# A change to a kernel

A Trainium2 kernel in raw Bass. Each change is traced through the code before it is run; then its result is given, and at the end why.

## The inputs

From the reference program:

~~~python
D_MODEL = 1024
BATCH = 1
SEQ = 512
DEPTH = 2
GRID_W = 64
CTX_LEN = 256
N_EVEN = (DEPTH + 1) // 2
N_ODD = DEPTH // 2
MLA_HEADS = 8
MLA_Q_RANK = 384
MLA_KV_RANK = 256
MLA_NOPE = 64
MLA_ROPE = 32
MLA_V = 64
MLA_QK = MLA_NOPE + MLA_ROPE
GQA_HEADS = 8
GQA_KV_HEADS = 2
GQA_DIM = 64
EVEN_SPLITS = (MLA_Q_RANK, MLA_KV_RANK, MLA_ROPE, GQA_HEADS * GQA_DIM,
               GQA_KV_HEADS * GQA_DIM, GQA_KV_HEADS * GQA_DIM)
EVEN_IN = sum(EVEN_SPLITS)
EVEN_MIX = MLA_HEADS * MLA_V + GQA_HEADS * GQA_DIM
MLSTM_HEADS = 8
MLSTM_QK = 64
MLSTM_V = 128
MLSTM_CONV = 3
MLSTM_CHUNK = 64
ODD_SPLITS = (2 * MLSTM_HEADS * MLSTM_QK, MLSTM_HEADS * MLSTM_V, MLSTM_HEADS * MLSTM_V, 4 * MLSTM_HEADS)
ODD_IN = sum(ODD_SPLITS)
D_FF = 2816
FFN_CONV = 3
Q_BLOCK = 128
ROPE_THETA = 10000.0
EPS = 1e-6
HEAD_DIM = 64
ATTN_HEADS = 8
KV_HEADS = 2
Q_PER_KV = ATTN_HEADS // KV_HEADS
ATTN_WIDTH = ATTN_HEADS * HEAD_DIM
KV_WIDTH = KV_HEADS * HEAD_DIM
WINDOW = 128
BLOCK = 128
def setup_inputs(seed=0):
    out = dict(first_inputs(seed))
    for name, value in second_inputs(seed + 1).items():
        if name != "x":
            out[name + "_2"] = value
    return out
def setup_inputs(seed=0):
    import zlib
    import numpy as np
    out = dict(_drawn_inputs(seed))
    spreads = {}
    factors = {'norm1_g': 4.199,
     'norm2_g': 2.668,
     'ffn_conv_b': 8.0,
     'mla_qa_g': 8.0,
     'mla_w_qb': 2.957,
     'mla_kva_g': 8.0,
     'mla_q_g': 8.0,
     'mla_k_g': 8.0,
     'gqa_q_g': 8.0,
     'gqa_k_g': 8.0,
     'ml_conv_b': 40.434,
     'ml_out_g': 6.998,
     'b_mod_2': 3.332,
     'g_post_2': 8.046,
     'sink_2': 24.367,
     'conv_b_2': 8.0}
    for name, (base, spread) in spreads.items():
        noise = np.random.default_rng([zlib.crc32(name.encode()), seed]).standard_normal(out[name].shape)
        drawn = base * np.exp(spread * noise) if base else spread * noise
        out[name] = __import__('jax').numpy.asarray(drawn.astype(out[name].dtype))
    for name, factor in factors.items():
        out[name] = (out[name] * factor).astype(out[name].dtype)
    return out
~~~

## The kernel

This version passes the check below. Parts that the changes do not touch are left out, as marked.

~~~python
from contextlib import ExitStack
import numpy as np
import concourse.bass as bass
from concourse import mybir
F32 = mybir.dt.float32
F32R = mybir.dt.float32r
ALU = mybir.AluOpType
AF = mybir.ActivationFunctionType
AX = mybir.AxisListType.X
P = 128
D = 1024
KD = D // P
CTX, LAT = 256, 512
TOK = CTX + LAT
HEADS = 8
# ... lines 16 to 35 left out
NO_PRODUCT = ("ada", "mod", "modsum")
# ... lines 37 to 76 left out
def mixed(main, extra, per=1, every=1, ahead=False):
# ... lines 78 to 206 left out
def numbered():
    ph = plan()
    for a, p in zip(ph, ph[1:]):
        if p[0] == "norm" and a[0] == "jobs":
            last = a[1][0:KD] if p[1]["id"] == "a1" else [j for j in a[1] if j.kind not in NO_PRODUCT][-KD:]
# ... lines 212 to 214 left out
        before = [b for b in ph[0:ph.index(a)] if b[0] != "reload"]
# ... lines 216 to 260 left out
    def wait_ge(self, sem, value):
        if value > self.seen.get(id(sem), 0):
            self.eng.wait_ge(sem, value)
            self.seen[id(sem)] = value
    def own(self):
        return self.steps.sems[self.name], self.count
    def mark(self, *key):
        self.count += 1
        self.also(*key)
        return self.steps.sems[self.name], 1
    def also(self, *key):
        if key:
            self.steps.at[key] = (self.name, self.count)
def build_program(nc, dram, step):
# ... lines 275 to 310 left out
    NE = sb("NE", [P, 4, 64], rest + 0.6875)
# ... lines 312 to 343 left out
    HX = sb("HX", [P, KD, LAT], 40)
    QA = sb("QA", [P, 4, 2, LAT], 56)
    LQ = sb("LQ", [P, 4, LAT], 104)
    LK = sb("LK", [P, 4, TOK], 112)
    MV = sb("MV", [P, 6, HEADS, P + 1], 124)
# ... lines 349 to 351 left out
    CST = sb("CST", [P, 4, 4, 2, P + 1], 173)
    MBAND = sb("MBAND", [P, 3, P], 189.25, F32R)
    GRR = sb("GRR", [P, 2, TOK], 164.25, F32R)
    XR = sb("XR", [P, KD, TOK], 0, F32R)
    PICKL = sb("PICKL", [P, P], 172.375, F32R)[:, :]
    MAXR, FALLR, PICK = GRR[:, 0, CTX:TOK], GRR[:, 1, CTX:TOK], GRR[:, 0, 0:P]
# ... lines 358 to 379 left out
    pairs = [ctx.enter_context(nc.psum_tensor(f"pair{i}", [P, D], F32)) for i in range(3)]
# ... lines 381 to 384 left out
    step.sems = {n: sem(n) for n in ("pe_done", "act_done", "dve_done", "pool_done")}
# ... lines 386 to 406 left out
    def mv_bank(half, t, pair):
        first = [(2, 0), (2, LAT), ("side0", 0), ("side1", 0)]
        own = [(pair, 0), (pair, LAT)]
        bank, c = (first + own if half == 0 else own + first)[t]
        return bank, ({"side0": side[0], "side1": side[1]}.get(bank) if bank in ("side0", "side1") else pairs[bank])[:, c:c + LAT]
# ... lines 412 to 425 left out
    def attn_pairs(which):
        pairs_of, made = [], []
        def pair(**kw):
# ... lines 429 to 432 left out
            if kw["L"] == CTX and kw["sink"] is None and kw["r"]:
                one = pairs_of.pop()
                kw = dict(one, both=True, last=kw["out"], q=list(zip(one["q"], kw["q"])), at=sum(x["both"] for x in pairs_of) % 2 * LAT)
# ... lines 436 to 489 left out
    def attn_turned(c):
        return (pairs[2][:, 0:LAT], pairs[2][:, LAT:D], side[1][:, :])[c % 3]
# ... lines 492 to 506 left out
    def ln_exp(act, dst, src, dim, key):
        n = dst.shape[0]
        act.wait_ge(*act.own())
        nc.scalar.activation(dst, src, AF.Ln, bias=EPSC[0:n, :], scale=1.0 / dim).then_inc(*act.mark(*(key + ("ln",))))
        act.wait_ge(*act.own())
        nc.scalar.activation(dst, dst, AF.Exp, scale=-0.5).then_inc(*act.mark(*(key)))
    def gate_row(h, d):
        return 64 * d + 4 * (h % 2) + h // 2
    def gate_col(h, d):
        return 8 * d + 4 * (h % 2) + h // 2
    WC = NE[:].rearrange("p a b -> p (a b)")[:, 0:96].rearrange("p (g t s) -> p g t s", g=8, s=2)
    GC = NE[:].rearrange("p a b -> p (a b)")[:, 96:160].rearrange("p (t r) -> p t r", r=16)
# ... lines 519 to 521 left out
        return ps.rearrange("p (t d x) -> p t d x", t=tiles, d=2)[:, :, :, 0:8]
    def fall(d):
        return HX[:, 6 + d, :]
    def key_weighted(i, d):
        return (X, HX)[i % 2][:, 0:6, 128 * d:128 * d + 128]
    def decay(h, d):
        return X[:, 4 * (h % 2) + 2 * d:4 * (h % 2) + 2 * d + 2, 0:CTX]
    def decay_tile(h, d, j):
        return X[:, 4 * (h % 2) + 2 * d + j // 2, j % 2 * P:j % 2 * P + P]
    def state_psum(d, t):
# ... lines 532 to 546 stand in the diff
        return (0, 1, 2) if d == 0 else (3, 2, 1)
    def fsin(f, s):
        return T[4][:, 384 * f + (0, 255)[s]:384 * f + (255, 382)[s]]
    def turned_halves(j):
        return T[4][:, 0:LAT] if j.src == "w_in_2" else RT_GQ[:, :]
    def norm_temp(q, s, k, a, b):
        t = (T[0], T[1], T[4], T[5])[k % 4]
        return t[:, LAT:TOK] if q["id"] == "s1" and s else t[:, a:b]
    def late_context(j):
        return j.more["at"] if j.kind == "qk" and j.src == "w_in_2" and j.layer == 1 and j.more["dst"] == "SQT" else None
    def fkey(l):
        return max(j.n for j in jobs if j.kind == "gc" and j.layer == l)
    def gate_columns_pe(pe, take, free, part):
        take(2)
        if part == 0:
# ... lines 562 to 565 left out
            free[2] = [("wread",)]
        else:
# ... lines 568 to 573 left out
            free[2] = [("neread",)]
    def mlstm_pe(pe, mm, take, free):
        for bank in (0, 1, 2, "side0", "side1"):
            take(bank)
# ... lines 578 to 581 left out
        def spread(out, i, d, rows):
            for s in range(2):
                r = gate_row(2 * i + s, d)
                ins = mm(out[64 * s:64 * s + 64, :], IDENT[:, r:r + 1].to_broadcast([P, 64]), rows, start=True, stop=True, tile_position=(0, 64 * s))
# ... lines 586 to 604 left out
        def states(i):
            if i:
                pe.wait_ge(*step("chain", i - 1))
                pe.wait_ge(*step("state0", i - 1))
            else:
                pe.wait_ge(*step("rbread"))
            for d in range(2):
                pe.wait_ge(*step("kw", i, d))
                for t in range(2):
                    for s in range(2):
                        mm(state_psum(d, 0)[64 * s:64 * s + 64, :], key_weighted(i, d)[:, t, 64 * s:64 * s + 64], MV[:, t, 2 * i + s, :],
                           start=t == 0, stop=t == 1, tile_position=(0, 64 * s))
                for n, j in enumerate(state_from(d)):
                    for s in range(2):
                        ins = mm(state_psum(d, 1 + n)[64 * s:64 * s + 64, :], key_weighted(i, d)[:, 2 + j, 64 * s:64 * s + 64], MV[:, 2 + j, 2 * i + s, :],
                                 start=True, stop=True, tile_position=(0, 64 * s))
                ins.then_inc(*pe.mark("mst", i, d))
        keys(0)
        falls(0, 0)
        keys(1)
        falls(0, 1)
        for i in range(4):
            states(i)
            if i + 2 < 4:
                keys(i + 2)
# ... lines 630 to 653 stand in the diff
                    ins = mm(score_psum(s)[:, j * P:j * P + P], LK[a:a + 64, i, CTX + j * P:CTX + j * P + P], LQ[a:a + 64, i, j * P:j * P + P],
# ... lines 655 to 679 stand in the diff
                pe.wait_ge(*step("chain", 3))
            else:
                pe.wait_ge(*step("hmul", h - 1))
            for j in range(4):
# ... lines 684 to 703 stand in the diff
        return (l, i) if i >= 0 else ((l - 1, FT + i) if l else (0, 0))
    def gate_rows_act(act, A):
        G, nM = GR[:, 0, :], GR[:, 1, :]
        act.wait_ge(*step("edges"))
        W = T[4]
        A(W[:, 0:CTX], G[:, 0:CTX], AF.Exp, bias=STAT[:, 8:9]).then_inc(*act.mark())
        for j in range(4):
            c = CTX + j * P
            A(W[:, c:c + P], G[:, c:c + P], AF.Exp, bias=STAT[:, 4 + j:5 + j]).then_inc(*act.mark())
        act.also("wrows")
        for j in range(4):
            A(AROW[:, j * P:j * P + P], nM[:, CTX + j * P:CTX + j * P + P], AF.Exp, bias=STAT[:, 12 + j:13 + j]).then_inc(*act.mark())
        A(AROW[:, LAT:LAT + 4], STAT[:, 16:20], AF.Exp).then_inc(*act.mark("arows"))
        A(T[0][:, CTX:TOK], T[0][:, CTX:TOK], AF.Exp).then_inc(*act.mark("nerows"))
    def mlstm_act(act, A):
        def falls(i, d):
            act.wait_ge(*step("ma", i, d))
            if i:
                act.wait_ge(*step("qa", i - 1, d))
            A(fall(d), side[0][:, :], AF.Copy, scale=1.0).then_inc(*act.mark("fallread", i, d))
        falls(0, 0)
        falls(0, 1)
        for i in range(4):
            for d in range(2):
                act.wait_ge(*step("mst", i, d))
                A(CST[:, i, state_from(d)[0], d, :], state_psum(d, 0), AF.Copy, scale=1.0).then_inc(*act.mark("state0", i, d))
            act.also("state0", i)
# ... lines 731 to 745 stand in the diff
                act.wait_ge(*step("mixed", h, j))
                A(LH[:, h, j * P:j * P + P], HX[:, h, j * P:j * P + P], AF.Square, accum_out=m[:, j:j + 1]).then_inc(*act.mark())
            act.wait_ge(*act.own())
            A(m, m, AF.Ln, bias=EPSC, scale=1.0 / P).then_inc(*act.mark())
            act.wait_ge(*act.own())
            A(m, m, AF.Exp, scale=-0.5).then_inc(*act.mark("hrstd", h))
            act.wait_ge(*act.own())
            for j in range(4):
                hx = HX[:, h, j * P:j * P + P]
                A(hx, hx, AF.Copy, scale=m[:, j:j + 1]).then_inc(*act.mark())
            act.also("hscaled", h)
        def high(h):
# ... lines 758 to 768 stand in the diff
        high(HEADS - 1)
    def gate_rows_dve(dve, V, part):
        TT, STT, TS = V.tensor_tensor, V.scalar_tensor_tensor, V.tensor_scalar
        F, S2, one, G, nM = T[0], T[1], T[4], GR[:, 0, :], GR[:, 1, :]
        M, mlat = T[0], nM[:, CTX:TOK]
        f, b = slice(0, 64), slice(64, 128)
        if part == 1:
            dve.wait_ge(*step("softplus"))
            dve.wait_ge(*step("mlsilu", 7))
            V.memset(one, 1.0).then_inc(*dve.mark())
            STT(F, nM, 0.0, T[5], ALU.min, ALU.subtract).then_inc(*dve.mark())
            dve.wait_ge(*dve.own())
            V.tensor_tensor_scan(S2[f, :], one[f, :], F[f, :], 0.0, ALU.mult, ALU.add).then_inc(*dve.mark())
        if part == 2:
            V.tensor_tensor_scan(S2[b, CTX - 1::-1], one[b, 0:CTX], F[b, CTX - 1::-1], 0.0, ALU.mult, ALU.add).then_inc(*dve.mark())
            dve.wait_ge(*dve.own())
            V.tensor_tensor_scan(S2[b, TOK - 1:CTX - 1:-1], one[b, 0:LAT], F[b, TOK - 1:CTX - 1:-1], S2[b, 0:1], ALU.mult, ALU.add).then_inc(*dve.mark())
# ... lines 786 to 793 left out
        if part == 4:
            dve.wait_ge(*dve.own())
            TS(nM, M, -1.0, None, ALU.mult).then_inc(*dve.mark())
            dve.wait_ge(*dve.own())
            TT(M[:, CTX:TOK], mlat, S2[:, CTX:TOK], ALU.subtract).then_inc(*dve.mark())
        if part == 5:
# ... lines 800 to 808 left out
            TS(STAT[:, 12:16], STAT[:, 0:4], -1.0, None, ALU.mult).then_inc(*dve.mark())
            TT(STAT[:, 16:20], STAT[:, 4:8], STAT[:, 0:4], ALU.subtract).then_inc(*dve.mark("edges"))
        if part == 6:
            V.memset(MV[:, :, :, P:P + 1], 1.0).then_inc(*dve.mark("vones"))
            V.tensor_copy(MBAND[:, 0, :], IDENT).then_inc(*dve.mark())
            V.tensor_copy(MBAND[:, 1:3, :], CONST[:, 4:6, :]).then_inc(*dve.mark("mband"))
    def gate_columns_dve(dve, V, part):
# ... lines 816 to 826 left out
        else:
            dve.wait_ge(*step("gcols"))
            V.tensor_copy(GC.rearrange("p t (d x) -> p t d x", d=2), gate_rows(pairs[2][:, 0:LAT], 4)).then_inc(*dve.mark())
            V.tensor_copy(NEC.rearrange("p t (d x) -> p t d x", d=2), gate_rows(pairs[2][:, LAT:D], 4)).then_inc(*dve.mark("neread"))
            dve.wait_ge(*step("wrows"))
            dve.wait_ge(*step("arows"))
            V.tensor_tensor(PICK, IDENT, ROTG, ALU.add).then_inc(*dve.mark())
            in_two_parts(MAXR, GR[:, 1, CTX:TOK], "maxparts")
            for d in range(2):
                for i in range(4):
                    r = gate_row(2 * i, d)
                    V.tensor_copy(PICKS[d][i].rearrange("p (s x) -> p s x", s=2), PICK[:, r:r + 5:4].unsqueeze(2).to_broadcast([P, 2, 64])).then_inc(*dve.mark("picks"))
            dve.wait_ge(*step("maxparts"))
            in_two_parts(FALLR, AROW[:, 0:LAT], "fallparts")
    def mlstm_dve(dve, V):
        TT, STT, TS = V.tensor_tensor, V.scalar_tensor_tensor, V.tensor_scalar
        dve.wait_ge(*step("rb"))
        V.tensor_copy(RB, side[1][:, 0:32]).then_inc(*dve.mark("rbread"))
        def weights(i):
# ... lines 846 to 848 left out
            for d in range(2):
                w = WC[:, 4 * d + i].unsqueeze(3).to_broadcast([P, 6, 2, 64])
                STT(key_weighted(i, d).rearrange("p t (s x) -> p t s x", s=2), pairs[i % 2][:, 0:TOK].rearrange("p (t s x) -> p t s x", t=6, s=2),
                    0.125, w, ALU.mult, ALU.mult).then_inc(*dve.mark("kw", i, d))
        def chain(i):
            dve.wait_ge(*step("rbread"))
            for n in range(3):
                for d in range(2):
                    j = state_from(d)[n]
                    to = j + 1 if d == 0 else j - 1
                    c = 8 * i + 4 * d + j
                    if n == 0:
                        dve.wait_ge(*step("state0", i, d))
                    else:
                        dve.wait_ge(*step("link", i, d, n - 1))
                    STT(CST[:, i, to, d, :], CST[:, i, j, d, :], RB[:, c:c + 1], state_psum(d, 1 + n), ALU.mult, ALU.add).then_inc(*dve.mark("link", i, d, n))
            dve.also("chain", i)
        weights(0)
        for i in range(4):
# ... lines 868 to 875 stand in the diff
        def mix(h):
# ... lines 877 to 886 stand in the diff
            c = gate_col(h, 0)
            TT(den, den, NEC[:, :, c:c + 9:8].rearrange("p j d -> p d j"), ALU.max).then_inc(*dve.mark())
            dve.wait_ge(*dve.own())
            V.reciprocal(rec, STAT[:, st:st + 8]).then_inc(*dve.mark())
# ... lines 891 to 901 stand in the diff
            dve.wait_ge(*step("mt", h))
            TT(LL[:, h, :], OS[:, h, :], LH[:, h, :].bitcast(F32), ALU.subtract).then_inc(*dve.mark("hmix", h))
# ... lines 904 to 917 stand in the diff
        low(HEADS - 1)
    @block.tensor
    def _(eng):
        pe = Engine(eng, "pe_done", step)
        free = {}
        uses = [0]
        mm = nc.tensor.matmul
        state = {"hready": [], "first": False, "columns": False, "low": False}
        def take(bank):
            for key in free.pop(bank, []):
                pe.wait_ge(*step(*key))
        def job(j, tokens=None, last=True, ks=None):
            if j.kind == "mod":
                return
            if j.kind == "modsum":
# ... lines 933 to 941 left out
                free["side1"] = [("arow",) + key]
# ... lines 943 to 948 left out
            if j.kind == "ada":
# ... lines 950 to 958 left out
                free["side1"] = [("arow", j.more["blk"], j.more["group"])]
# ... lines 960 to 985 left out
            if last:
                ins.then_inc(*pe.mark("mm", j.n))
                free[pr] = [("psum_read", j.n)]
        def values_by_tokens(j):
# ... lines 990 to 995 left out
            for t in range(6):
                bank, out = mv_bank(half, t, pair)
                if part == 0:
                    take(bank)
# ... lines 1000 to 1011 left out
            if part == 3:
                pe.also("mm", j.n)
                for t in range(6):
                    free[mv_bank(half, t, pair)[0]] = [("mv_out", half, 5)]
                if half == 0:
                    for bank in (2, "side0", "side1"):
                        free[bank] = []
            else:
                ins.then_inc(*pe.mark("mm", j.n))
        def ada_turn(j, bank):
            key = j.more["blk"], j.more["group"]
            take(bank)
# ... lines 1024 to 1027 left out
            free[bank] = [("mod",) + (key[0], 4 * key[1])]
        def mla(p):
            kv, ada, qs = mla_jobs(p)
            owed = []
            def adas(ns):
                while owed:
                    ada_turn(owed.pop(), "side0")
# ... lines 1035 to 1038 left out
            def tokens_first(j, at, t, width, first, last):
# ... lines 1040 to 1042 left out
                for c in range(0, width, 512):
# ... lines 1044 to 1047 left out
                    ins = mm(out, l, wh, start=False, stop=last)
# ... lines 1049 to 1061 left out
            for bank in (0, 1, 2, "side0"):
                take(bank)
# ... lines 1064 to 1067 left out
            for t in range(6):
# ... lines 1069 to 1072 left out
                ins = tokens_first(kv[0], 3, t, D, True, False)
                if t == 5:
                    ins.then_inc(*pe.mark("mm", kv[0].n))
                tokens_first(kv[1], 4, t, D, False, True).then_inc(*pe.mark("kv_made", t))
# ... lines 1077 to 1101 left out
            free[0], free[1] = [("q_read", 4)], [("q_read", 5)]
            free[2] = [("query_out", 5, c) for c in range(2)]
# ... lines 1104 to 1121 left out
        def sums_of(s, first, last, key):
            mm(sum_psum(s), ONES, first, start=True, stop=False)
            mm(sum_psum(s), ONES, last, start=False, stop=True).then_inc(*pe.mark(*key))
# ... lines 1125 to 1129 left out
        def low_sums(name, parts):
            sqs = low_squares[name]
            for k in range(len(sqs)):
                pe.wait_ge(*step("lsq", name, k))
                for c, out in parts:
                    ins = mm(out, ONES, sqs[k][:, c:c + out.shape[-1]], start=k == 0, stop=k == len(sqs) - 1, skip_group_check=True)
            ins.then_inc(*pe.mark("lss", name))
        def norm_sums(q, parts=(0, 1)):
# ... lines 1138 to 1145 left out
            free[2] = [("nrstd", q["id"], s, "ln") for s, a, b in lat_first(q["t0"]) if s in parts]
        for p in phases:
            if p[0] == "cvec":
                pe.wait_ge(consts_loaded, 16)
            elif p[0] == "jobs":
# ... lines 1151 to 1160 left out
                for stage, j in staged(js):
                    if stage == 0 and first and (j in held[0:-1] or j is between):
                        continue
                    elif stage == 0 and first and j is held[-1]:
                        for n in range(KD + lag):
                            for x, k in zip(held, (n, n, n - lag)):
                                if 0 <= k < KD:
                                    job(x, [(512, TOK), (CTX, 512)] if x in normed else None, last=k == KD - 1 and x not in normed, ks=[k])
# ... lines 1169 to 1172 left out
                    elif stage == 0 and j.kind == "addx" and j.src == "ffn_w_down" and j.more["col"] < 2:
                        job(j, ks=range(j.k - 1), last=False)
# ... lines 1175 to 1179 left out
                    elif stage == 0:
# ... lines 1181 to 1186 left out
                        if state["low"] and j.kind != "ada":
                            state["low"] = False
                            take(2)
                            take("side0")
                            low_sums("cq", [(0, pairs[2][:, 0:LAT]), (LAT, pairs[2][:, LAT:TOK])])
                            low_sums("ckv", [(0, side[0][:, :]), (LAT, pairs[2][:, TOK:D])])
# ... lines 1193 to 1240 left out
            elif p[0] == "attn":
# ... lines 1242 to 1253 left out
                def scores(p):
# ... lines 1255 to 1261 left out
                    last = [None, None]
# ... lines 1263 to 1269 left out
                    if w == "even" and not x["split"]:
                        pe.wait_ge(*step("query_out", (x["last"] if x["both"] else x["out"])[1], x["out"][0] // 2))
# ... lines 1272 to 1280 left out
                    elif x["split"]:
# ... lines 1282 to 1293 left out
                        for s in range(2):
                            last[s].then_inc(*pe.mark("s", w, p, s))
                    else:
                        for s in range(2):
# ... lines 1298 to 1300 left out
                            last[s].then_inc(*pe.mark("s", w, p, s))
# ... lines 1302 to 1309 left out
                            tiles = [2 * r + i for i in range(2) for r in range(2)] if x["both"] else range(a, b)
# ... lines 1311 to 1342 left out
                last = prs[-1]["c"][1][-1]
# ... lines 1344 to 1408 left out
    def _(eng):
        act = Engine(eng, "act_done", step)
        A = nc.scalar.activation
# ... lines 1412 to 1425 left out
        def epilogue(j, pr):
# ... lines 1427 to 1482 left out
            elif j.kind == "gate":
# ... lines 1484 to 1488 left out
                A(T[i % 2][:, 0:n], ps, AF.Identity, scale=par("ffn_w", (j.layer * 3 + 1) * FT + i), bias=par("ffn_b", j.layer * FT + i)).then_inc(*act.mark("cmid", j.n))
# ... lines 1490 to 1496 left out
            elif j.kind == "mlqk":
# ... lines 1498 to 1502 left out
                A(T[i % 2][:, 0:n], ps, AF.Identity, scale=par("ml_w", KD + i), bias=par("ml_b", i)).then_inc(*act.mark("cmid", j.n))
# ... lines 1504 to 1511 left out
                if i == 5:
                    act.wait_ge(*act.own())
                    A(T[5], T[5], AF.Exp, scale=-1.0).then_inc(*act.mark())
                    act.wait_ge(*act.own())
                    A(T[5], T[5], AF.Ln, bias=1.0).then_inc(*act.mark("softplus"))
# ... lines 1517 to 1523 left out
            elif j.kind == "gates":
# ... lines 1525 to 1527 left out
                A(GR[:, 1, :], rows, AF.Identity, bias=par("gate_f")).then_inc(*act.mark())
                A(GR[:, 0, :], rows, AF.Identity, bias=par("gate_i")).then_inc(*act.mark("psum_read", j.n))
# ... lines 1530 to 1560 left out
        def features_high(q, s, a, b, ks):
            t0 = q["t0"]
            for k in ks:
# ... lines 1564 to 1566 left out
                A(dst, t, AF.Identity, bias=modv(q["blk"], q["shift"] + k, s)).then_inc(*act.mark())
# ... lines 1568 to 1580 left out
        def mla(p):
            kv, ada, qs = mla_jobs(p)
            def root(dst, src, bias):
                A(dst, src, AF.Ln, bias=bias, scale=1.0 / 96).then_inc(*act.mark())
# ... lines 1585 to 1604 left out
            for t in range(6):
# ... lines 1606 to 1611 left out
                nc.scalar.copy(VM[:, t, :], pairs[t % 2][:, LAT:D]).then_inc(*act.mark("values", t))
# ... lines 1613 to 1641 left out
        def low_roots():
            act.wait_ge(*step("lss", "ckv"))
            for name, k, parts in (("cq", 3, [(0, TOK, pairs[2][:, 0:TOK])]),
                                   ("ckv", 2, [(0, LAT, side[0][:, :]), (LAT, TOK, pairs[2][:, TOK:D])])):
                for a, b, ps in parts:
                    A(low_root[name][:, a:b], ps, AF.Ln, bias=EPSC, scale=1.0 / (k * P)).then_inc(*act.mark("lrstd", name, "ln"))
            for name in ("cq", "ckv"):
                act.wait_ge(*step("lrstd", name, "ln"))
                A(low_root[name], low_root[name], AF.Exp, scale=-0.5).then_inc(*act.mark("lrstd", name))
# ... lines 1651 to 1671 left out
        for pi, p in enumerate(phases):
# ... lines 1673 to 1755 left out
            elif p[0] == "attn":
# ... lines 1757 to 1765 left out
                def exps(p, s):
# ... lines 1767 to 1770 left out
                    if x["both"]:
                        for r in range(2):
                            A(T[2 * (p % 2) + s][:, r * CTX:r * CTX + CTX], pairs[s][:, x["at"] + r * CTX:x["at"] + r * CTX + CTX], AF.Exp,
                              bias=attn_stat(x, s, 0)[:, r:r + 1], accum_out=attn_stat(x, s, 1)[:, r:r + 1]).then_inc(*act.mark("exp", w, p, s))
# ... lines 1775 to 1860 left out
    def _(eng):
        dve = Engine(eng, "dve_done", step)
        V = nc.vector
        TT, STT, TS = V.tensor_tensor, V.scalar_tensor_tensor, V.tensor_scalar
# ... lines 1865 to 1885 left out
        def sink_parts():
# ... lines 1887 to 1889 left out
            for n in range(2):
# ... lines 1891 to 1894 left out
                if n == 0:
                    TS(SINKF[:, 2, 0:2 * HEADS], SINKR[:, 0, 0:2 * HEADS].bitcast(F32), IDENT[:, 0:1], None, ALU.mult).then_inc(*dve.mark())
                dve.wait_ge(*dve.own())
            STT(SINKF[:, 3, 0:2 * HEADS], SINKR[:, 1, 0:2 * HEADS].bitcast(F32), IDENT[:, 1:2], SINKF[:, 2, 0:2 * HEADS], ALU.mult, ALU.add).then_inc(*dve.mark())
            dve.wait_ge(*dve.own())
            V.memset(SINKF[:, 3, 2 * HEADS:2 * HEADS + 2], 0.0).then_inc(*dve.mark())
            STT(SINKR[:, 3, 0:2 * HEADS], SINKF[:, 1, 0:2 * HEADS], IDENT[:, 2:3], SINKF[:, 3, 0:2 * HEADS], ALU.mult, ALU.add).then_inc(*dve.mark())
            dve.wait_ge(*dve.own())
            V.tensor_copy(SINKR[:, 3, 2 * HEADS:2 * HEADS + 2], SINKF[:, 3, 2 * HEADS:2 * HEADS + 2]).then_inc(*dve.mark("sinks"))
        def taps(dst, ps, t0, w0, w2, key):
            for a, b in conv_halves(t0):
                dve.wait_ge(*dve.own())
                STT(dst[:, a + 1:b], ps[:, a:b - 1], w0, dst[:, a + 1:b], ALU.mult, ALU.add).then_inc(*dve.mark())
                dve.wait_ge(*dve.own())
                STT(dst[:, a:b - 1], ps[:, a + 1:b], w2, dst[:, a:b - 1], ALU.mult, ALU.add).then_inc(*dve.mark())
            dve.also(*key)
        def epilogue(j, pr):
# ... lines 1912 to 1928 left out
            elif j.kind == "addx":
                dve.wait_ge(*step("mm", j.n))
                for s, a, b in lat_first(j.t0):
                    x = X[:, m["col"], j.t0 + a:j.t0 + b]
                    STT(x, pairs[pr][:, a:b], modv(m["blk"], m["gate"] + m["col"], s), x, ALU.mult, ALU.add).then_inc(*dve.mark("xcol", j.n, s))
# ... lines 1934 to 1939 left out
            elif j.kind == "cc":
# ... lines 1941 to 1947 left out
                TS(Y[:, i, 0:n], CV[:, i, 0:n], w[1], par("sc_b", l * 2 + i), ALU.mult, ALU.add).then_inc(*dve.mark())
# ... lines 1949 to 1958 left out
            elif j.kind == "yout":
# ... lines 1960 to 1963 left out
                elif i < KD - 1:
                    dve.wait_ge(*dve.own())
                    TT(T[2][:, 0:n], T[2][:, 0:n], T[i % 2][:, 0:n], ALU.add).then_inc(*dve.mark("pacc", j.layer, i))
        def accumulate(q, k):
# ... lines 1968 to 1971 left out
            if k:
                dve.wait_ge(*dve.own())
                TT(T[2][:, 0:n], T[2][:, 0:n], T[k % 2][:, 0:n], ALU.add).then_inc(*dve.mark("nacc", q["id"], k))
        def add_post(l, k, s, a, b):
            t0 = 0 if l == 0 else CTX
            x = X[:, k, t0 + a:t0 + b]
            STT(YB[:, k, a:b], YB[:, k, a:b], PAB[:, s, k:k + 1], T[3][:, a:b], ALU.mult, ALU.mult).then_inc(*dve.mark())
            dve.wait_ge(*dve.own())
            TT(x, x, YB[:, k, a:b], ALU.add).then_inc(*dve.mark("xfin", l, s, k))
        def mod_block(j):
# ... lines 1982 to 1993 left out
            for k in range(2):
                for v in range(2):
                    w, c, acc = MODW[:, j.b % 4, k, :], CVF[:, blk > 1, 2 * q + k, v:v + 1], ACC[:, g % 2, v, :]
                    if (q, k) == (0, 0):
                        TS(acc, w, c, None, ALU.mult).then_inc(*dve.mark("msum", j.b, k, v))
                    else:
                        dve.wait_ge(*step("msum", j.b if k else j.b - 1, 1 - k, v))
                        STT(acc, w, c, acc, ALU.mult, ALU.add).then_inc(*dve.mark("msum", j.b, k, v))
# ... lines 2002 to 2004 left out
        def feature(q, s, a, b, k):
            t0, t = q["t0"], norm_temp(q, s, k, a, b)
            dve.wait_ge(*dve.own())
            STT(t, X[:, k, t0 + a:t0 + b], AB[:, s, k:k + 1], T[3][:, a:b], ALU.mult, ALU.mult).then_inc(*dve.mark("nmul", q["id"], s, k))
        def feature_low(q, s, a, b, k):
            t0, t = q["t0"], norm_temp(q, s, k, a, b)
            dve.wait_ge(*step("nhi", q["id"], s, k))
            STT(HL[:, k, t0 + a:t0 + b], t, modv(q["blk"], q["shift"] + k, s), HH[:, k, t0 + a:t0 + b].bitcast(F32), ALU.add, ALU.subtract).then_inc(*dve.mark("hlo", q["id"], s, k))
        def low_feature(name, k):
# ... lines 2014 to 2016 left out
            STT(src[:, k, :], src[:, k, :], par(g, k), low_root[name], ALU.mult, ALU.mult).then_inc(*dve.mark())
# ... lines 2018 to 2021 left out
        def scale_stage(j):
            m = j.more
            if j.kind == "modsum":
# ... lines 2025 to 2028 left out
                for t in range(2):
                    got = pairs[2][:, t * P:t * P + P].rearrange("p (s h x) -> p h s x", s=2, h=2)[:, :, :, 0]
                    to = MOD[:, c:c + 8].rearrange("p (h t s) -> p h t s", h=2, t=2)[:, :, t, :]
                    TT(to, got, PAR[:, b + t:b + t + 3:2].unsqueeze(2).to_broadcast([P, 2, 2]), ALU.add).then_inc(*dve.mark())
# ... lines 2033 to 2035 left out
            if j.kind == "ada":
# ... lines 2037 to 2042 left out
                V.tensor_reduce(to, strips, AX, ALU.add).then_inc(*dve.mark())
                dve.wait_ge(*dve.own())
                TT(to, to, PAR[:, b + 4 * g:b + 4 * g + 4].unsqueeze(2).to_broadcast([P, 4, 2]), ALU.add).then_inc(*dve.mark())
# ... lines 2046 to 2055 left out
            if j.kind == "qk" and "norm" in m:
# ... lines 2057 to 2060 left out
                STT(ring_of[m["dst"]][0:j.m, m["at"], :], pairs[pr][0:j.m, 0:TOK], g, R[0:j.m, :], ALU.mult, ALU.mult).then_inc(*dve.mark("scaled", j.n))
                dve.also("psum_read", j.n)
        def rope_stage(j):
# ... lines 2064 to 2074 left out
            TT(x, x, t, ALU.add).then_inc(*dve.mark("roped", j.n))
        def rope_key():
# ... lines 2077 to 2089 left out
            V.tensor_reduce(KBIAS, KRT, AX, ALU.add).then_inc(*dve.mark())
            TT(KRG, KRG, gains("mk_r", 6), ALU.mult).then_inc(*dve.mark())
            dve.wait_ge(*dve.own())
            TS(KBIAS, KBIAS, 1.0 / 96, EPS, ALU.mult, ALU.add).then_inc(*dve.mark("krope_bias"))
# ... lines 2094 to 2099 left out
            TT(x, x, t, ALU.add).then_inc(*dve.mark())
        def mla(p):
# ... lines 2102 to 2104 left out
            def query(t):
# ... lines 2106 to 2108 left out
                V.tensor_reduce(QSUM[t % 2], by_heads(T[4]), AX, ALU.add).then_inc(*dve.mark("q_sum", t))
# ... lines 2110 to 2128 left out
                TT(x, x, tmp[:, :, :], ALU.add).then_inc(*dve.mark("queries", t))
            rope_key()
            for t in range(6):
                dve.wait_ge(*step("k_squared", t))
                V.tensor_reduce(KSUM[t % 2], T[4][:, 0:LAT].rearrange("p (h x) -> p h x", x=64), AX, ALU.add).then_inc(*dve.mark("k_sum", t))
# ... lines 2134 to 2140 left out
                TT(KT[t % 2][:, :, 64:96], KRG[:, t, :].unsqueeze(1).to_broadcast([P, HEADS, 32]), heads(r, 32), ALU.mult).then_inc(*dve.mark("keys", t))
# ... lines 2142 to 2158 left out
        for pi, p in enumerate(phases):
# ... lines 2160 to 2162 left out
            if p[0] == "cvec":
# ... lines 2164 to 2168 left out
                for g, dim in ((par("mq_g", p=64), 96), (PAR[:, PARAMS["mq_r"]:PARAMS["mq_r"] + 32], 96), (par("gq_g"), 64)):
                    TS(g, g, float(dim ** -0.5), None, ALU.mult).then_inc(*dve.mark())
                sink_parts()
                dve.also("xready", "a1")
            elif p[0] == "jobs":
# ... lines 2174 to 2177 left out
                for stage, j in staged(js):
                    if stage == 0 and j.kind not in ("mod", "modsum"):
# ... lines 2180 to 2187 left out
                        if summed(j) or j.kind == "tokmaj":
                            side_jobs = [x for x in js[:i] if x.alt == j.alt and (summed(x) or x.kind == "tokmaj")]
                            last = side_jobs[-1] if side_jobs else None
                            step.at[("sqfree", j.n)] = step.at.get(("ss" if summed(last) else "vturn", last.n), ("dve_done", 0)) if last else ("dve_done", 0)
                            side_jobs = [x for x in side_jobs if summed(x)]
                            last = side_jobs[-1] if side_jobs else None
# ... lines 2194 to 2246 left out
            elif p[0] == "norm":
# ... lines 2248 to 2253 left out
                for s in range(2):
                    c = modcol(q["blk"]) + 2 * q["scale"] + s
                    dve.wait_ge(*dve.own())
                    STT(AB[:, s, :], MOD[:, c:c + 2 * KD - 1:2], 1.0, g, ALU.add, ALU.mult).then_inc(*dve.mark())
# ... lines 2258 to 2274 left out
            elif p[0] == "attn":
                w = p[1]
                prs = attn_pairs(w)
                def negmax(p, s):
                    x = prs[p]
                    nm, got = attn_stat(x, s, 0), pairs[s][:, 0:x["wide"]]
                    if x["both"]:
                        got = pairs[s][:, x["at"]:x["at"] + LAT].rearrange("p (r x) -> p r x", r=2)
                    dve.wait_ge(*step("s", w, p, s))
                    V.tensor_reduce(nm, got, AX, ALU.max, negate=True).then_inc(*dve.mark("nmax", w, p, s))
# ... lines 2285 to 2291 left out
                def scale(p, s):
# ... lines 2293 to 2297 left out
                    for r in range(1 + x["both"]):
                        t = T[2 * (p % 2) + s][:, r * CTX:r * CTX + x["L"]]
                        TS(t, t, inv[:, r:r + 1], None, ALU.mult).then_inc(*dve.mark("scaled", w, p, s))
# ... lines 2301 to 2348 left out
            elif p[0] == "fourier":
# ... lines 2350 to 2353 left out
                for f in range(2):
                    pr = uses[0] % 2
                    uses[0] += 1
                    for s, at, size in ((0, 0, LAT), (1, LAT, CTX))[0:2 - l]:
# ... lines 2358 to 2360 left out
                        TT(to[:, 1:h], c[:, 1:h], fsin(f, s), ALU.add).then_inc(*dve.mark())
# ... lines 2362 to 2393 left out
    def _(eng):
        pool = Engine(eng, "pool_done", step)
        for p in phases:
            if p[0] == "attn":
                w = p[1]
                prs = attn_pairs(w)
                if w == "even":
                    for k in range(4):
                        last = max(i for i, x in enumerate(prs) if not x["split"] and not x["both"] and x["out"][0] == min(k, 1))
                        n = TOK if k < 2 else CTX
                        pool.wait_ge(*step("s", w, last, 1))
                        pool.wait_ge(*step("oread", w, prs[last]["b"]))
# ... lines 2406 to 2418 left out
            elif p[0] == "mlstm":
                for i in range(4):
                    for d in range(2):
                        pool.wait_ge(*step("fallread", i, d))
                        nc.gpsimd.tensor_tensor(QA[:, i, d, :], LQ[:, i, :], fall(d), ALU.mult).then_inc(*pool.mark("qa", i, d))
# ... lines 2424 to 2462 left out
    step.known = True
# ... lines 2464 to 2557 left out
    both = np.concatenate([tokens(x["ctx"]), tokens(x["x"])], 2)
# ... lines 2559 to 2568 left out
    step = Steps()
# ... lines 2570 to 2574 left out
~~~

## The check

Each version is built for the chip and then run in the instruction-level simulator with its race detector on. The run must end, and the outputs must be finite and agree with the reference within bounds. A version can fail by a data race, a semaphore race, a deadlock, NaN or inf, wrong values, a read of memory that it has not written, or a refusal by the build. The simulator fills memory that was never written with NaN and refuses most reads of bytes that still belong to an earlier tile. The race detector takes semaphore waits and drains, with what follows from them, as order. Queue order serves between TensorE's matmuls and transposes, except in the row-tile case below; on another engine it does not order a compute instruction's write after an earlier compute instruction's read, whatever the distance. It also counts as data races, when nothing orders them, two engines on one PSUM bank and 32-partition quadrant, reads included; two matmuls from different row tiles of one tiling mode into one bank and quadrant; and two Pool instructions in which different Q7 cores both read or both write the same 16 partitions, the cores being counted from each operand's start partition. A wait on an engine's compute instruction covers its earlier compute instructions. Most reads of SBUF or PSUM bytes last written under another tensor's name are refused, padding included.

## Change 1, to the kernel above

~~~diff
--- before.py
+++ after.py
@@ -532,15 +532,14 @@
         n = 4 * d + t
         bank = (pairs[2][:, 0:LAT], pairs[2][:, LAT:D], side[1][:, :])[n // 3]
         return bank[:, n % 3 * (P + 1):(n % 3 + 1) * (P + 1)]
-    def out_places(h):
-        return (pairs[2], pairs[1][:, LAT:D]) if h == HEADS - 1 else (pairs[0], pairs[1][:, 0:LAT])
-    def out_psum(h, d, j):
-        three, last = out_places(h)
+    def out_psum(d, j):
         if j == 3:
-            return last[:, d * (P + 1):(d + 1) * (P + 1)]
-        return three[:, d * LAT + j * (P + 1):d * LAT + (j + 1) * (P + 1)]
-    def out_dens(h, d):
-        return out_places(h)[0][:, d * LAT + P:d * LAT + 3 * (P + 1):P + 1]
+            return (pairs[1][:, 0:P + 1], pairs[2][:, LAT:LAT + P + 1])[d]
+        return pairs[0][:, d * LAT + j * (P + 1):d * LAT + (j + 1) * (P + 1)]
+    def out_dens(d):
+        return pairs[0][:, d * LAT + P:d * LAT + 3 * (P + 1):P + 1], out_psum(d, 3)[:, P:P + 1]
+    def max_bank(h, d):
+        return pairs[2][:, d * LAT:d * LAT + LAT] if h < 2 else pairs[2][:, 0:LAT]
     def score_psum(h):
         return side[0][:, :] if h % 2 else pairs[1][:, LAT:D]
     def state_from(d):
@@ -630,24 +629,26 @@
             if i + 1 < 4:
                 falls(i + 1, 0)
                 falls(i + 1, 1)
-        def negmax(h):
-            for d in range(2):
-                bank = pairs[2][:, d * LAT:d * LAT + LAT]
-                if h == 0:
-                    pe.wait_ge(*step("chain", 3))
-                    pe.wait_ge(*step("state0", 3))
-                else:
-                    pe.wait_ge(*step("decay", h - 1, d))
-                r = gate_row(h, d)
-                mm(bank, PICK[:, r:r + 1].to_broadcast([P, P]), MAXR, start=True, stop=False)
-                mm(bank, MBAND[:, 0, :], MBAND[:, 1 + d, :].unsqueeze(1).to_broadcast([P, 4, P]), start=False, stop=True).then_inc(*pe.mark("mnm", h, d))
+        def negmax(h, d):
+            if h == 0:
+                pe.wait_ge(*step("chain", 3))
+                pe.wait_ge(*step("state0", 3))
+            elif h == 1:
+                pe.wait_ge(*step("decay", 0, d))
+            elif d == 1:
+                pe.wait_ge(*step("decay", h - 1, 0))
+            else:
+                pe.wait_ge(*step("decay", h, 1))
+            r = gate_row(h, d)
+            mm(max_bank(h, d), PICK[:, r:r + 1].to_broadcast([P, P]), MAXR, start=True, stop=False)
+            mm(max_bank(h, d), MBAND[:, 0, :], MBAND[:, 1 + d, :].unsqueeze(1).to_broadcast([P, 4, P]), start=False, stop=True).then_inc(*pe.mark("mnm", h, d))
         def scores(i):
             if i == 0:
                 pe.wait_ge(*step("kw", 3, 1))
                 pe.wait_ge(*step("fallread", 3, 1))
             else:
-                pe.wait_ge(*step("weighed", 2 * i - 2, 1))
-                pe.wait_ge(*step("weighed", 2 * i - 1, 1))
+                pe.wait_ge(*step("weighed", 2 * i - 2, 0))
+                pe.wait_ge(*step("weighed", 2 * i - 1, 0))
             for j in range(4):
                 for s in range(2):
                     a = 64 * s
@@ -655,25 +656,22 @@
                              start=True, stop=True, tile_position=(a, 0))
                     if j == 3:
                         ins.then_inc(*pe.mark("ms", 2 * i + s))
-        def outs(h):
+        def outs(h, d):
             i, a = h // 2, 64 * (h % 2)
             if h == 0:
                 pe.wait_ge(*step("kw", 3, 1))
-            elif h < HEADS - 1:
+                pe.wait_ge(*step("decay", 1, 1))
+            elif d == 1:
+                pe.wait_ge(*step("back", h - 1, 3))
+            else:
                 pe.wait_ge(*step("mixed", h - 1))
-            else:
-                for d in range(2):
-                    pe.wait_ge(*step("decay", h, d))
-                pe.wait_ge(*step("weighed", h - 1, 1))
-            pe.wait_ge(*step("qa", i, 1))
-            for d in range(2):
-                for j in range(4):
-                    mm(out_psum(h, d, j), QA[a:a + 64, i, d, j * P:j * P + P], CST[a:a + 64, i, j, d, :], start=j == 0 or (d, j) == (0, 3), stop=False, skip_group_check=True)
-            for d in range(2):
-                pe.wait_ge(*step("weighed", h, d))
-                for j in range(4):
-                    ins = mm(out_psum(h, d, j), decay_tile(h, d, j), MV[:, 2 + j, h, :], start=False, stop=True, skip_group_check=True)
-            ins.then_inc(*pe.mark("mo", h))
+            pe.wait_ge(*step("qa", i, d))
+            for j in range(4):
+                mm(out_psum(d, j), QA[a:a + 64, i, d, j * P:j * P + P], CST[a:a + 64, i, j, d, :], start=j in (0, 3), stop=False, skip_group_check=True)
+            pe.wait_ge(*step("weighed", h, d))
+            for j in range(4):
+                ins = mm(out_psum(d, j), decay_tile(h, d, j), MV[:, 2 + j, h, :], start=False, stop=True, skip_group_check=True)
+            ins.then_inc(*pe.mark("mo", h, d))
         def turn(h):
             pe.wait_ge(*step("hscaled", h))
             if h == 0:
@@ -684,20 +682,24 @@
                 ins = nc.tensor.transpose(side[1][:, j * P:j * P + P], HX[:, h, j * P:j * P + P], IDENT)
             ins.then_inc(*pe.mark("mt", h))
         for h in range(2):
-            negmax(h)
+            for d in (1, 0):
+                negmax(h, d)
         scores(0)
         for h in range(HEADS):
-            outs(h)
+            outs(h, 1)
+            if h and h + 1 < HEADS:
+                negmax(h + 1, 0)
+            outs(h, 0)
+            if h + 2 < HEADS:
+                negmax(h + 2, 1)
             if h:
                 turn(h - 1)
-            if h + 2 < HEADS:
-                negmax(h + 2)
-                if h % 2 == 0:
-                    scores(h // 2 + 1)
+            if h + 2 < HEADS and h % 2 == 0:
+                scores(h // 2 + 1)
         turn(HEADS - 1)
         n = HEADS - 1
         free[0] = free[1] = free[2] = [("mixed", n)]
-        free["side0"] = [("weighed", n, 1)]
+        free["side0"] = [("weighed", n, 0)]
         free["side1"] = [("hmul", n)]
     def prev_val(j, back):
         i, l = j.more["i"] - back, j.layer
@@ -731,15 +733,14 @@
             if i + 1 < 4:
                 falls(i + 1, 0)
                 falls(i + 1, 1)
-        def decays(h):
-            for d in range(2):
-                act.wait_ge(*step("mnm", h, d))
-                if h >= 2:
-                    act.wait_ge(*step("mo", h - 2))
-                c = gate_col(h, d)
-                for j in range(4):
-                    A(decay_tile(h, d, j), pairs[2][:, d * LAT + j * P:d * LAT + j * P + P], AF.Exp, bias=GC[:, j, c:c + 1]).then_inc(*act.mark())
-                act.also("decay", h, d)
+        def decays(h, d):
+            act.wait_ge(*step("mnm", h, d))
+            if h >= 2:
+                act.wait_ge(*step("mo", h - 2, d))
+            c = gate_col(h, d)
+            for j in range(4):
+                A(decay_tile(h, d, j), max_bank(h, d)[:, j * P:j * P + P], AF.Exp, bias=GC[:, j, c:c + 1]).then_inc(*act.mark())
+            act.also("decay", h, d)
         def rms(h):
             m = STAT[:, 32 * (h % 2) + 16:32 * (h % 2) + 20]
             for j in range(4):
@@ -758,11 +759,14 @@
             act.wait_ge(*step("hmul", h))
             nc.scalar.copy(LH[:, h, :], OS[:, h, :]).then_inc(*act.mark("hhi", h))
         act.wait_ge(*step("mst", 3, 1))
-        decays(0)
-        decays(1)
+        for h in range(2):
+            for d in (1, 0):
+                decays(h, d)
         for h in range(HEADS):
+            if h and h + 1 < HEADS:
+                decays(h + 1, 0)
             if h + 2 < HEADS:
-                decays(h + 2)
+                decays(h + 2, 1)
             rms(h)
             if h:
                 high(h - 1)
@@ -868,8 +872,7 @@
             if i + 1 < 4:
                 weights(i + 1)
             chain(i)
-        def weigh(h):
-            for d in range(2):
+        def weigh(h, d):
                 dve.wait_ge(*step("ms", h))
                 dve.wait_ge(*step("decay", h, d))
                 STT(decay(h, d), score_psum(h).rearrange("p (c x) -> p c x", c=2), 0.125, decay(h, d), ALU.mult, ALU.mult).then_inc(*dve.mark("weighed", h, d))
@@ -877,10 +880,11 @@
             st = 32 * (h % 2)
             den = STAT[:, st:st + 8].rearrange("p (d j) -> p d j", d=2)
             rec = STAT[:, st + 8:st + 16]
-            dve.wait_ge(*step("mo", h))
-            for d in range(2):
-                V.tensor_copy(den[:, d, 0:3], out_dens(h, d)).then_inc(*dve.mark())
-            V.tensor_copy(den[:, :, 3], out_places(h)[1][:, P:2 * (P + 1):P + 1]).then_inc(*dve.mark())
+            for d in (1, 0):
+                dve.wait_ge(*step("mo", h, d))
+                three, last = out_dens(d)
+                V.tensor_copy(den[:, d, 0:3], three).then_inc(*dve.mark())
+                V.tensor_copy(den[:, d, 3:4], last).then_inc(*dve.mark())
             dve.wait_ge(*dve.own())
             STT(STAT[:, st:st + 8], STAT[:, st:st + 8], -1.0, STAT[:, st:st + 8], ALU.mult, ALU.max).then_inc(*dve.mark())
             dve.wait_ge(*dve.own())
@@ -891,11 +895,11 @@
             dve.wait_ge(*dve.own())
             for j in range(4):
                 hx = HX[:, h, j * P:j * P + P]
-                TS(hx, out_psum(h, 1, j)[:, 0:P], rec[:, 4 + j:5 + j], None, ALU.mult).then_inc(*dve.mark("back", h, j))
+                TS(hx, out_psum(1, j)[:, 0:P], rec[:, 4 + j:5 + j], None, ALU.mult).then_inc(*dve.mark("back", h, j))
             for j in range(4):
                 hx = HX[:, h, j * P:j * P + P]
                 dve.wait_ge(*step("back", h, j))
-                STT(hx, out_psum(h, 0, j)[:, 0:P], rec[:, j:j + 1], hx, ALU.mult, ALU.add).then_inc(*dve.mark("mixed", h, j))
+                STT(hx, out_psum(0, j)[:, 0:P], rec[:, j:j + 1], hx, ALU.mult, ALU.add).then_inc(*dve.mark("mixed", h, j))
             dve.also("mixed", h)
         def low(h):
             dve.wait_ge(*step("hhi", h))
@@ -904,14 +908,17 @@
         def gate(h):
             dve.wait_ge(*step("mt", h))
             STT(OS[:, h, :], side[1][:, :], par("out_g", h), OS[:, h, :], ALU.mult, ALU.mult).then_inc(*dve.mark("hmul", h))
-        weigh(0)
-        weigh(1)
+        for h in range(2):
+            for d in (1, 0):
+                weigh(h, d)
         for h in range(HEADS):
+            if h and h + 1 < HEADS:
+                weigh(h + 1, 0)
             mix(h)
             if h:
                 gate(h - 1)
             if h + 2 < HEADS:
-                weigh(h + 2)
+                weigh(h + 2, 1)
             if h:
                 low(h - 1)
         gate(HEADS - 1)
~~~

### Trace

1. Hunks in diff order.
- `out_psum(d, j)`: tiles 0-2 of direction d go to pairs[0] half d. Tile 3 goes to pairs[1] first half (d 0) or pairs[2] second half (d 1). The last head's separate place is gone. `out_dens(d)` and `max_bank(h, d)` are added.
- PE `negmax` is split by d and gets new waits. `scores` waits on `weighed(.,0)`.
- PE `outs` is split by d, with keys `mo, h, d`.
- PE loop order changes, and `free["side0"]` names `weighed(7,0)`.
- ACT `decays(h, d)` waits on `mo(h-2, d)`, and its order is changed.
- DVE `weigh(h, d)` is split. `mix` copies the denominators per direction, and the DVE loop order is changed.

2. Banks, numbered 0-1 for pairs[0], 2-3 for pairs[1], 4-5 for pairs[2], 6 for side[0], 7 for side[1]. Outputs of d 0: banks 0 and 2. Outputs of d 1: banks 1 and 5. Scores: bank 3 (even h), bank 6 (odd h). Maxima: bank 4, plus bank 5 for h below 2 with d 1. Turns: bank 7. Bank 5 is shared over time between the early maxima and d 1 outputs. Bank 4 now serves both directions from h = 2.

3. Operand bounds. `three` starts at d*512+128 with step 129 and end d*512+387, so it reads 128, 257 and 386: three columns, matching `den[:, d, 0:3]`. `last` is column 128 of a 129-wide slice, one column for `den[:, d, 3:4]`. Three tiles take 387 of 512 columns, inside one bank. Each copy has one PSUM input. All legal.

4. Accumulate flags. `start=j in (0, 3)`: for d 1, j=0 clears bank 1 and writes columns 0-128; j=1 and j=2 find clear bits and overwrite; j=3 clears bank 5. For d 0 the same holds with banks 0 and 2. The Trainium skill's PSUM page says a `first_mm` matmul clears the bits of the whole 2 KiB bank, so a second start in bank 0 or 1 would do harm, but j=3 lies in another bank. The decay matmuls then add with `start=False`. Nothing else starts a group in banks 0, 1, 2 or 5 between the two: within one `outs(h, d)` no other matmul is issued.

5. First trips on bank 5. PE issues `negmax(0,1)` in 5 after `chain 3` and `state0 3`, `negmax(0,0)` in 4, `negmax(1,1)` in 5 after `decay(0,1)`, `negmax(1,0)` in 4 after `decay(0,0)`. Can `outs(0,1)` write bank 5 while ACT still reads it? `pe.wait_ge(*step("decay", 1, 1))` stands before it, and `act.also("decay", h, d)` follows the fourth exponential. Closed. Banks 0-2 were read last for key weighting, and `kw, 3, 1`, the last of those DVE instructions, is awaited.

6. Bank 4 from h = 2. `negmax(2,1)`, after `outs(0,0)`, waits on `decay(1,0)`, the last reader of the bank. `negmax(2,0)`, between `outs(1,1)` and `outs(1,0)`, waits on `decay(2,1)`. `negmax(3,1)` waits on `decay(2,0)`, and `negmax(7,0)` at trip 6 on `decay(7,1)`. The chain alternates, and every maximum is consumed before its overwrite.

7. Output reuse. `outs(1,1)` waits on `back(0,3)`. Readers of banks 1 and 5 are the den copies of d 1, issued earlier on DVE, and the `back` multiplies for j = 0..3. A wait on an instruction covers its earlier ones, so all are done. Meanwhile DVE reads banks 0 and 2 for `mixed`; PE writes 1 and 5, so there is no collision. `outs(1,0)` waits on `mixed(0)`, which follows every read of 0 and 2. Is the reverse direction safe: DVE copies d 1 denominators after `mo(h,1)` while PE writes `outs(h,0)`? Those are banks 1 and 5 against 0 and 2, and the intervening `negmax(h+1,0)` is bank 4. Closed.

8. Row tiles. `outs` of odd h uses rows 64-127 and of even h rows 0-63, into the same banks. Two such matmuls must be ordered by more than the queue. Head h+1, d 1 waits on `back(h,3)`, issued on DVE after its wait on `mo(h,1)`; d 0 waits on `mixed(h)`, after `mo(h,0)`. So they are ordered by semaphore. `scores` keeps s = 0 in bank 3 and s = 1 in bank 6, one row tile per bank.

9. Score banks. `scores(1)` waits on `weighed(0,0)` and `weighed(1,0)`. DVE order is `weigh(0,1)`, `weigh(0,0)`, `weigh(1,1)`, `weigh(1,0)`, so d 0 is the later for each head. For head 3, `weigh(3,1)` is issued in trip 1 and `weigh(3,0)` at the start of trip 2, again d 1 first. The new waits are the right ones, as is `free["side0"]` with `weighed(7,0)`.

10. Decay tiles in X. `decays(2,1)` overwrites planes 2-3, read by PE in `outs(0,1)` and both read and written by `weigh(0,1)`. It waits on `mo(0,1)`, and that matmul itself followed `weighed(0,1)`. `decays(2,0)` waits on `mo(0,0)`. The early writes over key-weighted X follow `mst, 3, 1`. Closed.

11. SBUF side of `mix`. Den of d 1 is written before `mo(h,0)`. From h = 2, the `den` and `rec` columns of that STAT half were last used by `mix(h-2)`, and `mix(h-1)` has own-waits in between, covering those reads. The copies are followed by `dve.wait_ge(*dve.own())`. HX plane h is written only after both `mo` waits; for h = 6, where the plane held `fall(0)`, `mo(6,0)` follows `qa(3,0)`, the Pool read of it.

12. Deadlock, trip 0. PE: `outs(0,1)`, `outs(0,0)`, `negmax(2,1)`, `scores(1)`, all fed by the preamble. ACT: `decays(2,1)`, `rms(0)` after `mixed(0)`. DVE: `mix(0)`, `weigh(2,1)`. Trip 1: DVE begins with `weigh(2,0)`, needing `decay(2,0)`, needing `mnm(2,0)`, needing `outs(1,1)`, which needs `back(0,3)` and `weighed(1,1)`, both earlier. Then `mix(1)` needs `outs(1,0)`, which needs `weighed(1,0)`, also earlier.

13. Middle trip 2. PE `outs(2,1)` needs `weighed(2,1)` from DVE trip 0; `negmax(3,0)` needs `decay(3,1)` from ACT trip 1; `outs(2,0)` needs `weighed(2,0)` from DVE trip 1; `negmax(4,1)` needs `decay(3,0)` from ACT trip 2, before `rms(2)`; `turn(1)` needs `hscaled(1)` and `hmul(0)`; `scores(2)` needs `weighed(3,0)`, first on DVE in trip 2. DVE then does `mix(2)`, `gate(1)` after `mt(1)`, `weigh(4,1)` after `ms(4)` and `decay(4,1)`. No cycle appears.

14. Last trips. `weigh(7,1)` comes at DVE trip 5 and `weigh(7,0)` at trip 6, both before PE trip 7. `negmax` at trip 6 issues only (7,0). `turn(6)` and `turn(7)` follow the outputs. Removing the special place for head 7 just makes it wait like the others. `free[0..2]` on `mixed(7)` covers bank 4 through `weighed(7,0)` and `decay(7,0)`, and bank 5 through `back(7,3)`.

15. Removed key `("mo", h)`: every printed user takes d now. Left-out lines cannot be examined for another user.

16. Weighing. Waits match the last readers on every bank, the queues admit an order, and the arithmetic is unchanged. The riskiest new access is tile 3 of d 1 written into bank 5, used earlier for maxima; `step("decay", 1, 1)` closes it at first use and `step("back", h - 1, 3)` later. The forecast is a pass.

Verdict before the run: it passes the check (chance of passing: 88 in 100).

### Result

The version passed the check. It also gave the right result on a Trainium2 chip.

## Why change 1 passed

A near version failed with a data race:

~~~text
PsumBankConflict: PSUM bank conflict (core 0): PE WRITE(side0) and the earlier DVE READ(side0) both use PSUM bank 6, partitions 0-31, and nothing orders them: the earlier instruction is DVE instruction #1239 and engine PE is only synchronized with DVE instructions through #1238.
[cut]
~~~

From that version to this one:

~~~diff
--- before.py
+++ after.py
@@ -648,6 +648,6 @@
                 pe.wait_ge(*step("fallread", 3, 1))
             else:
-                pe.wait_ge(*step("weighed", 2 * i - 2, 1))
-                pe.wait_ge(*step("weighed", 2 * i - 1, 1))
+                pe.wait_ge(*step("weighed", 2 * i - 2, 0))
+                pe.wait_ge(*step("weighed", 2 * i - 1, 0))
             for j in range(4):
                 for s in range(2):
@@ -700,5 +700,5 @@
         n = HEADS - 1
         free[0] = free[1] = free[2] = [("mixed", n)]
-        free["side0"] = [("weighed", n, 1)]
+        free["side0"] = [("weighed", n, 0)]
         free["side1"] = [("hmul", n)]
     def prev_val(j, back):
~~~

Splitting the work by direction reverses DVE's last reader of a score bank. `for d in (1, 0):` weighs direction 1 before direction 0, and later heads issue `weigh(h + 2, 1)` in one trip and `weigh(h + 1, 0)` in the next. So the PE must wait on direction 0 before `scores` rewrites the bank: `pe.wait_ge(*step("weighed", 2 * i - 1, 0))`. A wait on an engine's compute instruction covers its earlier compute instructions, so this covers direction 1 too.

The near version still waited on direction 1. The message shows the PE writing side0, bank 6, ordered only through DVE #1238 while the earlier read is #1239. `side[0]` holds the odd head's scores, and `weigh(1, 1)` and `weigh(1, 0)` are adjacent DVE instructions. The pair is therefore likely `scores(1)` against `weigh(1, 0)`.

Bank 3 escapes there: `outs(0, 0)` has already made the PE wait on `weighed(0, 0)`. The `free["side0"]` line also differs, but `outs(7, 0)` has already waited on `weighed(7, 0)`.

The deciding rule, from the check's text and the PSUM skill page, is that two engines on one bank and quadrant need an order, reads included. Before this change direction 1 was weighed last, so the old waits were right.

The trace in hindsight. The forecast was right, and step 9 decided it: it recounts DVE order for heads 0, 1 and 3 and finds direction 0 last, which is what the near version's waits missed. The bank map, the 387 columns, the alternation of bank 4 and the trips for heads 2, 3, 4 and 7 recount correctly. Step 16 names bank 5 as the riskiest access; the near run failed in bank 6, a place step 9 had closed. The pass settles the doubt left open in step 15 about unseen users of the old `mo` key. The chip's right result agrees but does not by itself prove every ordering.

To carry over. When a change reverses or splits the order in which an engine reads a PSUM bank, check that the waits before the bank's next write cover the reader that is now last.
